# A change to a kernel

A Trainium2 kernel in Tile for eight cores. Each change is traced through the code before it is run; then its result is given, and at the end why.

## The inputs

From the reference program:

~~~python
D_MODEL = 1024
BATCH = 1
SEQ = 1024
DEPTH = 1
RET_HEADS = 8
RET_QK = 64
RET_V = 64
RET_WIDTH = RET_HEADS * RET_V
DIFF_HEADS = 4
DIFF_QK = 64
DIFF_V = 2 * DIFF_QK
DIFF_WIDTH = DIFF_HEADS * DIFF_V
MIX_WIDTH = RET_WIDTH + DIFF_WIDTH
W_RQ = RET_HEADS * RET_QK
W_RK = RET_HEADS * RET_QK
W_RV = RET_WIDTH
W_RG = RET_WIDTH
W_DQ = DIFF_HEADS * 2 * DIFF_QK
W_DK = DIFF_HEADS * 2 * DIFF_QK
W_DV = DIFF_WIDTH
IN_WIDTH = W_RQ + W_RK + W_RV + W_RG + W_DQ + W_DK + W_DV
IN_SPLITS = (W_RQ, W_RQ + W_RK, W_RQ + W_RK + W_RV, W_RQ + W_RK + W_RV + W_RG,
             W_RQ + W_RK + W_RV + W_RG + W_DQ, W_RQ + W_RK + W_RV + W_RG + W_DQ + W_DK)
CHUNK = 128
Q_BLOCK = 128
ROPE_BASE = 10000.0
SUBLN_EPS = 1e-5
LN_EPS = 1e-5
N_EXPERTS = 16
N_GROUPS = 4
EXPERTS_PER_GROUP = N_EXPERTS // N_GROUPS
TOP_K = 2
D_EXPERT = 512
ALPHA = (2 * DEPTH) ** 0.25
BETA = (8 * DEPTH) ** -0.25
N_MOD = 6
kernel_name = 'hybrid_retention_diffattn_moe_deepnorm_adaln'
~~~

The reference program's inputs, by name, type and shape, before any split over the cores:

~~~text
x: bfloat16 [1, 1024, 1024]
c: bfloat16 [1, 1024]
w_ada: bfloat16 [1, 1024, 6144]
b_ada: bfloat16 [1, 6144]
w_in: bfloat16 [1, 1024, 3584]
w_out: bfloat16 [1, 1024, 1024]
lambda_q1: bfloat16 [1, 64]
lambda_k1: bfloat16 [1, 64]
lambda_q2: bfloat16 [1, 64]
lambda_k2: bfloat16 [1, 64]
diff_subln: bfloat16 [1, 128]
ln_mix_g: bfloat16 [1, 1024]
ln_mix_b: bfloat16 [1, 1024]
ln_ffn_g: bfloat16 [1, 1024]
ln_ffn_b: bfloat16 [1, 1024]
router_w: bfloat16 [1024, 16]
router_b: bfloat16 [16]
w_gate: bfloat16 [1, 16, 1024, 512]
w_up: bfloat16 [1, 16, 1024, 512]
w_down: bfloat16 [1, 16, 512, 1024]
~~~

## The kernel

This version passes the check below. Parts that the changes do not touch are left out, as marked.

~~~python
import math
import ml_dtypes
import numpy as np
import concourse.bass as bass
import concourse.tile as tile
from concourse import mybir
BF = mybir.dt.bfloat16
F32 = mybir.dt.float32
OP = mybir.AluOpType
ACT = mybir.ActivationFunctionType
AX = mybir.AxisListType
ALL = ("core_a", "core_b", "hbm")
GROUPS = [list(range(8))]
# ... lines 14 to 16 left out
NB = 11
NA = 6
RND = 12582912.0
# ... lines 20 to 44 left out
def _consts():
    i = np.arange(128)
    ident = np.eye(128)
# ... lines 48 to 56 left out
    iota = np.broadcast_to(i[None, :], (128, 128))
# ... lines 58 to 60 left out
    thr = np.broadcast_to(thr, (128, 128))
    val = np.stack([np.broadcast_to(i[:, None], (128, 8)), np.broadcast_to(m[None, :], (128, 8)), np.ones((128, 8))], 2).reshape(128, 24)
    blki = np.broadcast_to(1.0 * np.arange(NB)[None, :], (128, NB))
    ahi = float(np.float32(ml_dtypes.bfloat16(ALPHA)))
    return np.concatenate([ident, perm, tri_ji, neg_ij, neg_ji, tri_strict, ones, iota, thr, ident * ahi, ident * (ALPHA - ahi),
                           val, blki, i[:, None] % 16], 1).astype(ml_dtypes.bfloat16)
def kernel(tc, ins, outs):
    nc = tc.nc
    out = outs[0]
    V, S, T, G = nc.vector, nc.scalar, nc.tensor, nc.gpsimd
    PSUM = bass.MemoryType.PSUM
    rope_d = nc.inline_tensor(_rope_tables(), name="rope_tables")
    const_d = nc.inline_tensor(_consts(), name="const_mats")
    with (
        tc.tile_pool(name="cst", bufs=1) as cst,
        tc.tile_pool(name="wk", bufs=2) as wk,
        tc.tile_pool(name="dr", bufs=1, space=bass.MemoryType.DRAM) as dr,
        tc.tile_pool(name="psA", bufs=2, space=PSUM) as psA,
        tc.tile_pool(name="psB", bufs=2, space=PSUM) as psB,
        tc.tile_pool(name="psC", bufs=1, space=PSUM) as psC,
    ):
        pid = nc.sync.partition_id()
        pid2 = nc.scalar.partition_id()
        xt = cst.tile([128, 1024], BF, name="xt")
        nc.sync.dma_start(out=xt[:], in_=ins["x"][0, :, :])
        c8 = cst.tile([8, 128], BF, name="c8")
        nc.scalar.dma_start(out=c8[:], in_=ins["c"][0, :].rearrange("(k p) -> k p", p=128))
        cm = cst.tile([128, CMW], BF, name="cm")
        nc.scalar.dma_start(out=cm[:, 0:128], in_=const_d[:, 0:128])
        ident, perm, tri, negij, negji, tris, onesm, iota, thr, idahi, idalo = (cm[:, 128 * a:128 * (a + 1)] for a in range(11))
        valc = cm[:, 1408:1432].rearrange("p (s c) -> p s c", c=3)
        blki = cm[:, 1432:1432 + NB]
        mod16 = cm[:, 1432 + NB:1433 + NB]
        wa1 = cst.tile([128, 8, 256], BF, name="wa1", tag="wa1")
        nc.sync.dma_start(out=wa1[:], in_=ins["w_ada"][0, :, bass.ds(pid * 256, 256)].rearrange("(k p) n -> p k n", p=128))
        ba = cst.tile([1, 768], BF, name="ba")
        nc.scalar.dma_start(out=ba[:, 0:256], in_=ins["b_ada"][0:1, bass.ds(pid2 * 256, 256)])
        nc.scalar.dma_start(out=ba[:, 256:768], in_=ins["b_ada"][0:1, bass.ds(pid2 * 512 + 2048, 512)])
        win = cst.tile([128, 8, 512], BF, name="win", tag="W8")
        w_in = ins["w_in"]
        def load_win(eng, dst, src):
            eng.dma_start(out=win[:, :, dst:dst + 64], in_=w_in[0, :, src].rearrange("(k p) n -> p k n", p=128))
        load_win(nc.sync, 128, bass.ds(pid * 64 + 2048, 64))
        load_win(nc.sync, 192, bass.ds(pid * 64 + 2560, 64))
        load_win(nc.sync, 0, bass.ds(pid * 64, 64))
        load_win(nc.sync, 64, bass.ds(pid * 64 + 512, 64))
        hd = nc.scalar.snap((pid2 // 2) * 128 + 3072)
        nc.scalar.dma_start(out=win[:, :, 384:512], in_=w_in[0, :, bass.ds(hd, 128)].rearrange("(k p) n -> p k n", p=128))
        load_win(nc.scalar, 320, bass.ds(pid2 * 64 + 1024, 64))
        load_win(nc.scalar, 256, bass.ds(pid2 * 64 + 1536, 64))
        mhalf = cst.tile([128, 8], F32, name="mhalf")
        G.memset(mhalf[:], -0.5)
        ones1b = cst.tile([1, 128], BF, name="ones1b")
        V.memset(ones1b[:], 1.0)
        def layer_norm_stats(src, name, n=128):
            st = wk.tile([128, 2, 6], F32, name=name + "_st", tag="bnst")
            for h in range(2):
                V.bn_stats(out=st[0:n, h, :], in_=src[0:n, h * 512:(h + 1) * 512])
            mv = wk.tile([128, 2], F32, name=name + "_mv", tag="bnmv")
            V.bn_aggr(out=mv[0:n, :], in_=st[0:n, :, :])
            rs = wk.tile([128, 1], F32, name=name + "_rs", tag="bnrs")
# ... lines 122 to 127 stand in the diff
                T.transpose(out=pt[:, k, :], in_=src_fn(k), identity=ident)
            S.copy(out=dst[:, 0:4, :], in_=pt[:, 0:4, :])
            V.tensor_copy(out=dst[:, 4:8, :], in_=pt[:, 4:8, :])
        mv, rs = layer_norm_stats(xt, "lnx")
        xn = wk.tile([128, 1024], BF, name="xn", tag="rowbf")
        V.tensor_scalar(out=xn[:], in0=xt[:], scalar1=mv[:, 0:1], scalar2=rs[:], op0=OP.subtract, op1=OP.mult)
        xT = cst.tile([128, 8, 128], BF, name="xT", tag="tr8")
        transpose8(lambda k: xn[:, k * 128:(k + 1) * 128], xT, "xTp")
        cT_ps = psC.tile([128, 8], BF, name="cT_ps", tag="sm")
        T.transpose(out=cT_ps[:], in_=c8[:], identity=ident[0:8, 0:8])
        cT = cst.tile([128, 8], F32, name="cT")
        V.tensor_copy(out=cT[:], in_=cT_ps[:])
        cth = cst.tile([128, 8], F32, name="cth")
        S.activation(out=cth[:], in_=cT[:], func=ACT.Tanh, scale=0.5)
        V.tensor_scalar(out=cth[:], in0=cth[:], scalar1=0.5, scalar2=0.5, op0=OP.mult, op1=OP.add)
        sc = cst.tile([128, 8], BF, name="sc")
        V.tensor_tensor(out=sc[:], in0=cT[:], in1=cth[:], op=OP.mult)
        mod1 = cst.tile([1, 256], F32, name="mod1")
        mp1 = psB.tile([1, 256], F32, name="mp1", tag="b")
        for k in range(8):
            T.matmul(out=mp1[:], lhsT=sc[:, k:k + 1], rhs=wa1[:, k, :], start=k == 0, stop=k == 7)
        V.tensor_tensor(out=mod1[:], in0=mp1[:], in1=ba[:, 0:256], op=OP.add)
# ... lines 150 to 153 left out
        wout = cst.tile([128, 8, 1024], BF, name="wout", tag="big2")
        wgu = cst.tile([128, 2, 16, 8, 64], BF, name="wgu")
        wd = cst.tile([128, 8, 1024], BF, name="wd")
# ... lines 157 to 159 left out
        with tc.collective(replica_groups=GROUPS, shared_outs=[hall[:], m1a[:]], sems=3) as cc:
            inc0 = cc.remote_dma_broadcast_einops(m1a[:], mod1[:], remote_sem=cc.sems[0], repeat="R p f -> S (R p) f")
            incs = []
            for h in range(2):
                incs.append(cc.remote_dma_broadcast_einops(
                    hall[:, :, 4 * h:4 * h + 4, :].rearrange("p r k t -> p r (k t)"),
                    xT[:, 4 * h:4 * h + 4, :].rearrange("p k t -> p (k t)"),
                    remote_sem=cc.sems[1 + h], repeat="R p f -> S p R f"))
            with tc.issue_after(cc.last_trigger.ins):
                for t in (cm[0:1, 128:129], rope[0:1, 0, 0:1], wa2[0:1, 0, 0:1]):
                    G.memset(t, 0.0)
            cc.wait_inc(cc.sems[0], inc0, acquire=[m1a[:]])
            for h in range(2):
                cc.wait_inc(cc.sems[1 + h], incs[h], acquire=[hall[:, :, 4 * h:4 * h + 4, :]])
        nc.sync.dma_start(out=wa2[:], in_=ins["w_ada"][0, :, bass.ds(pid * 512 + 2048, 512)].rearrange("(k p) n -> p k n", p=128))
        nc.sync.dma_start(out=cm[:, 128:CMW], in_=const_d[:, 128:CMW])
        nc.sync.dma_start(out=rope[:], in_=rope_d[bass.ds(pid, 1), :, :].rearrange("o p (a n) -> (o p) a n", a=2))
        subl = cst.tile([128, 1], BF, name="subl")
        rb = cst.tile([128, 16], BF, name="rb")
        rw = cst.tile([128, 8, 16], BF, name="rw")
        lq = cst.tile([128, 4, 64], BF, name="lq")
        gated = [wout[0:1, 0, 0:1], wgu[0:1, 0, 0, 0, 0:1], wgu[0:1, 1, 0, 0, 0:1], wgu[0:1, 0, 8, 0, 0:1], wgu[0:1, 1, 8, 0, 0:1], wd[0:1, 0, 0:1],
                 *(bc[nm][0:1, 0:1] for nm in bc), subl[0:1, 0:1], rb[0:1, 0:1], rw[0:1, 0, 0:1], lq[0:1, 0, 0:1]]
        def late_loads():
            nc.sync.dma_start(out=wout[:], in_=ins["w_out"][0, :, :].rearrange("(k p) n -> p k n", p=128))
            for nm in bc:
                nc.sync.dma_start(out=bc[nm][:], in_=ins[nm][0, :].partition_broadcast(128))
            nc.sync.dma_start(out=subl[:], in_=ins["diff_subln"][0, :].rearrange("(p o) -> p o", o=1))
            nc.sync.dma_start(out=rb[:], in_=ins["router_b"][:].partition_broadcast(128))
            nc.sync.dma_start(out=rw[:], in_=ins["router_w"][:, :].rearrange("(p k) n -> p k n", k=8))
            for a, nm in enumerate(("lambda_q1", "lambda_k1", "lambda_q2", "lambda_k2")):
                nc.sync.dma_start(out=lq[:, a, :], in_=ins[nm][0, :].partition_broadcast(128))
            for e in range(0, 16, 8):
                for c, nm in enumerate(("w_gate", "w_up")):
                    nc.sync.dma_start(out=wgu[:, c, e:e + 8, :, :], in_=ins[nm][0, e:e + 8, :, :].rearrange("e (p k) n -> p e k n", k=8))
            nc.sync.dma_start(out=wd[:], in_=ins["w_down"][0, :, :, :].rearrange("(j b) h n -> (b h) j n", b=2))
        id8 = cst.tile([8, 8], F32, name="id8")
        V.tensor_copy(out=id8[:], in_=ident[0:8, 0:8])
        sel8 = cst.tile([8, 8, 128], BF, name="sel8")
        V.tensor_copy(out=sel8[:], in_=id8[:].unsqueeze(2).broadcast_to([8, 8, 128]))
        mcp = psC.tile([128, 2, 8], F32, name="mcp", tag="sm")
        for b in range(2):
            T.matmul(out=mcp[:, b, :], lhsT=m1a[:, b * 128:(b + 1) * 128], rhs=id8[:], start=True, stop=True)
        mcv = mcp[:].rearrange("p b r -> p r b")
        sh1 = cst.tile([128, 8], BF, name="sh1")
        V.tensor_copy(out=sh1[:].rearrange("p (r b) -> p r b", b=2), in_=mcv[:, 0:4, :])
        sc1 = cst.tile([128, 8], F32, name="sc1")
        V.tensor_scalar(out=sc1[:].rearrange("p (r b) -> p r b", b=2), in0=mcv[:, 4:8, :], scalar1=1.0, scalar2=None, op0=OP.add)
        ws = cst.tile([128, 8, 512], BF, name="ws", tag="wsb")
        for k in range(8):
            V.tensor_scalar(out=ws[:, k, :], in0=win[:, k, :], scalar1=sc1[:, k:k + 1], scalar2=None, op0=OP.mult)
        bq_ps = psC.tile([128, 2], F32, name="bq_ps", tag="sm")
        for m in range(2):
            for k in range(8):
# ... lines 214 to 219 stand in the diff
        bv = cst.tile([1, 256], BF, name="bv")
        V.tensor_copy(out=bv[:], in_=bv_ps[:])
        bvb_ps = psC.tile([128, 256], F32, name="bvb_ps", tag="sm")
        T.matmul(out=bvb_ps[:], lhsT=ones1b[0:1, :], rhs=bv[0:1, :], start=True, stop=True)
        bvb = cst.tile([128, 256], BF, name="bvb")
        V.tensor_copy(out=bvb[:], in_=bvb_ps[:])
        E = mybir.EngineType
        man = tc.manual_schedule(engines={E.PE, E.DVE, E.Activation})
        man.__enter__()
        att = cst.tile([65, 4, 1024], BF, name="att", tag="f8")
        dqT, dkT, rqT, rkT = att[:, 0, :], att[:, 1, :], att[0:64, 2, :], att[0:64, 3, :]
        V.memset(dkT[64:65, :], 1.0)
# ... lines 232 to 234 left out
        rg = cst.tile([128, 8, 64], F32, name="rg")
        rgt = cst.tile([128, 8, 64], F32, name="rgt")
# ... lines 237 to 239 left out
        r1, r2 = rot[:, 0, :], rot[:, 1, :]
        sndR = cst.tile([128, 8, 64], BF, name="sndR")
        sndD = cst.tile([128, 8, 128], BF, name="sndD")
        HC = [slice(0, 512), slice(512, 1024)]
        def proj_qk(m):
            p = psA.tile([128, 1024], F32, name="pqk", tag="a")
            for kk in range(0, 8, 4):
                for h in range(2):
                    for k in range(kk, kk + 4):
                        T.matmul(out=p[:, HC[h]], lhsT=ws[:, k, m * 128:(m + 1) * 128],
                                 rhs=hall[:, 4 * h:4 * h + 4, k, :], start=k == 0, stop=k == 7)
            return p
        def proj_v(q):
            pv = psB.tile([128, 2, 256], F32, name="pv", tag="b")
            for a in range(2):
                for k in range(8):
                    T.matmul(out=pv[:, a, :], lhsT=hall[:, 2 * q + a, k, :], rhs=ws[:, k, 256:512], start=k == 0, stop=k == 7)
            V.tensor_tensor(out=va[:, 2 * q:2 * q + 2, 0:192], in0=pv[:, :, 64:256], in1=bvb[:, 64:256].unsqueeze(1).broadcast_to([128, 2, 192]), op=OP.add)
            V.tensor_tensor(out=rg[:, 2 * q:2 * q + 2, :], in0=pv[:, :, 0:64], in1=bvb[:, 0:64].unsqueeze(1).broadcast_to([128, 2, 64]), op=OP.add)
            S.activation(out=rgt[:, 2 * q:2 * q + 2, :], in_=rg[:, 2 * q:2 * q + 2, :], func=ACT.Tanh, scale=0.5)
        def scores(n):
            L = (n + 1) * 128
            sp = psA.tile([128, 1024], F32, name="sp", tag="a") if n > 3 else psB.tile([128, 512], F32, name="spb", tag="b")
            for c0 in range(0, L, 512):
                c1 = min(L, c0 + 512)
                last = c1 == L
                T.matmul(out=sp[:, c0:c1], lhsT=dqT[0:64, n * 128:L], rhs=dkT[0:64, c0:c1], start=True, stop=not last)
                if last:
                    T.matmul(out=sp[:, L - 128:L], lhsT=ident, rhs=negij, start=False, stop=True)
            V.tensor_reduce(out=mx[:, n:n + 1], in_=sp[:, 0:L], axis=AX.X, op=OP.max)
        def max_row(q):
            mrow = psC.tile([1, 256], F32, name="mrow", tag="sm")
            for a in range(2):
                T.matmul(out=mrow[0:1, a * 128:(a + 1) * 128], lhsT=mx[:, 2 * q + a:2 * q + a + 1], rhs=ident, start=True, stop=True)
            S.mul(out=dqT[64:65, q * 256:(q + 1) * 256], in_=mrow[0:1, :], mul=-1.0)
        def probs(n):
            L = (n + 1) * 128
            st = psA.tile([128, 1024], F32, name="stp", tag="a")
            for j in range(n + 1):
                T.matmul(out=st[:, j * 128:(j + 1) * 128], lhsT=dkT[:, j * 128:(j + 1) * 128], rhs=dqT[:, n * 128:L], start=True, stop=j < n)
            T.matmul(out=st[:, n * 128:L], lhsT=ident, rhs=negji, start=False, stop=True)
            S.activation(out=PT[:, n, 0:L], in_=st[:, 0:L], func=ACT.Exp)
        def weigh(n):
            po = psB.tile([128, 129], F32, name="po", tag="b")
            for j in range(n + 1):
                T.matmul(out=po[:], lhsT=PT[:, n, j * 128:(j + 1) * 128], rhs=va[:, j, 64:193], start=j == 0, stop=j == n)
            ri = wk.tile([128, 1], F32, name="ri", tag="ri")
            V.reciprocal(out=ri[:], in_=po[:, 128:129])
            V.tensor_scalar(out=sndD[:, n, :], in0=po[:, 0:128], scalar1=ri[:], scalar2=None, op0=OP.mult)
        pB = proj_qk(1)
        for h in range(2):
            V.tensor_scalar(out=dqT[0:64, HC[h]], in0=pB[0:64, HC[h]], scalar1=bq[0:64, 1:2], scalar2=0.125, op0=OP.add, op1=OP.mult)
            S.activation(out=dkT[0:64, HC[h]], in_=pB[64:128, HC[h]], func=ACT.Identity, bias=bq[64:128, 1:2])
        mod2 = cst.tile([1, 512], BF, name="mod2")
        mp2 = psC.tile([1, 512], F32, name="mp2", tag="sm")
        for k in range(8):
            T.matmul(out=mp2[:], lhsT=sc[:, k:k + 1], rhs=wa2[:, k, :], start=k == 0, stop=k == 7)
        V.tensor_tensor(out=mod2[:], in0=mp2[:], in1=ba[:, 256:768], op=OP.add)
        m2a = cst.tile([8, 512], BF, name="m2a")
        with tc.collective(replica_groups=GROUPS, shared_outs=[m2a[:]], sems=1) as cc:
            inc = cc.remote_dma_broadcast_einops(m2a[:], mod2[:], remote_sem=cc.sems[0], repeat="R p f -> S (R p) f")
            with tc.issue_after(cc.last_trigger.ins):
                for t in gated:
                    G.memset(t, 0.0)
            cc.wait_inc(cc.sems[0], inc, acquire=[m2a[:]])
        late_loads()
        pA = proj_qk(0)
        S.activation(out=qk[:], in_=pA[:], func=ACT.Identity, bias=bq[:, 0:1])
# ... lines 308 to 323 stand in the diff
        def mod_rows(a):
            for h in range(2):
                mb = psC.tile([128, 512], F32, name="mb", tag=("sm", "tr")[h])
# ... lines 327 to 350 stand in the diff
                T.matmul(out=st_ps[:, n, :], lhsT=kt[:, m, :], rhs=va[:, m, 0:64], start=m == 0, stop=m == n)
        stt = cst.tile([64, 7, 64], BF, name="stt")
        S.copy(out=stt[:], in_=st_ps[:])
        sm = cst.tile([128, 8, 128], BF, name="smask")
        for q in range(2):
            sps = psB.tile([128, 4, 128], F32, name="sps", tag="b")
            for a in range(4):
# ... lines 358 to 375 stand in the diff
        V.tensor_scalar(out=rs_[:], in0=rs_[:], scalar1=1.0 / 64, scalar2=None, op0=OP.mult)
        rc = cst.tile([128, 8, 64], F32, name="rc", tag="f2a")
        V.tensor_tensor(out=rc[:], in0=ro[:], in1=rs_[:].unsqueeze(2).broadcast_to([128, 8, 64]), op=OP.subtract)
        weigh(2)
        probs(4)
        rq2 = cst.tile([128, 8, 64], F32, name="rq2", tag="f2b")
        S.activation(out=rq2[:], in_=rc[:], func=ACT.Square)
        weigh(3)
        probs(5)
        rv_ = wk.tile([128, 8], F32, name="rvar", tag="rvar")
        V.tensor_reduce(out=rv_[:], in_=rq2[:], axis=AX.X, op=OP.add)
        V.tensor_scalar(out=rv_[:], in0=rv_[:], scalar1=1.0 / 64, scalar2=EPS, op0=OP.mult, op1=OP.add)
        G.tensor_tensor(out=rv_[:], in0=rv_[:], in1=mhalf[:, 0:8], op=OP.pow)
        weigh(4)
        V.tensor_tensor(out=rc[:], in0=rc[:], in1=rv_[:].unsqueeze(2).broadcast_to([128, 8, 64]), op=OP.mult)
        V.tensor_tensor(out=sndR[:], in0=rc[:], in1=rg[:], op=OP.mult)
        probs(6)
        weigh(5)
        probs(7)
        weigh(6)
        weigh(7)
# ... lines 397 to 399 left out
        with tc.collective(replica_groups=GROUPS, shared_outs=[rcvR[:], rcvD[:]], sems=2) as cc:
            inc = cc.remote_dma_broadcast_einops(rcvR[:], sndR[:], remote_sem=cc.sems[1], rearrange="R p S f -> S p R f")
            inc2 = cc.remote_dma_broadcast_einops(rcvD[:], sndD[:], remote_sem=cc.sems[0], rearrange="R p S f -> S p R f")
            cc.wait_inc(cc.sems[1], inc, acquire=[rcvR[:]])
            cc.wait_inc(cc.sems[0], inc2, acquire=[rcvD[:]])
        lp = wk.tile([128, 2, 64], F32, name="lp", tag="lp")
        V.tensor_tensor(out=lp[:], in0=lq[:, 0:4:2, :], in1=lq[:, 1:4:2, :], op=OP.mult)
        ls = wk.tile([128, 2], F32, name="ls", tag="ls")
        V.tensor_reduce(out=ls[:], in_=lp[:], axis=AX.X, op=OP.add)
        S.activation(out=ls[:], in_=ls[:], func=ACT.Exp)
        nlam = cst.tile([128, 1], F32, name="nlam")
        V.tensor_tensor(out=nlam[:], in0=ls[:, 1:2], in1=ls[:, 0:1], op=OP.subtract)
        V.tensor_scalar(out=nlam[:], in0=nlam[:], scalar1=-(0.8 - 0.6), scalar2=None, op0=OP.add)
        sub8 = cst.tile([128, 1], F32, name="sub8")
        V.tensor_scalar(out=sub8[:], in0=subl[:], scalar1=0.8, scalar2=None, op0=OP.mult)
        rr = rcvD[:].rearrange("p (h c) f -> p h c f", c=2)
        df = cst.tile([128, 4, 128], F32, name="df", tag="f2a")
        V.scalar_tensor_tensor(out=df[:], in0=rr[:, :, 1, :], scalar=nlam[:], in1=rr[:, :, 0, :], op0=OP.mult, op1=OP.add)
        dsq = cst.tile([128, 4, 128], F32, name="dsq", tag="f2b")
        S.activation(out=dsq[:], in_=df[:], func=ACT.Square)
        dv_ = wk.tile([128, 4], F32, name="dvar", tag="dvar")
        V.tensor_reduce(out=dv_[:], in_=dsq[:], axis=AX.X, op=OP.add)
        V.tensor_scalar(out=dv_[:], in0=dv_[:], scalar1=1.0 / 128, scalar2=EPS, op0=OP.mult, op1=OP.add)
        G.tensor_tensor(out=dv_[:], in0=dv_[:], in1=mhalf[:, 0:4], op=OP.pow)
        dfb = cst.tile([128, 4, 128], BF, name="dfb")
        for j in range(4):
            V.tensor_scalar(out=dfb[:, j, :], in0=df[:, j, :], scalar1=dv_[:, j:j + 1], scalar2=None, op0=OP.mult)
        catT = cst.tile([128, 8, 128], BF, name="catT", tag="tr8")
        ctp = psC.tile([128, 4, 128], BF, name="ctp", tag="sm")
        for k in range(4):
            T.transpose(out=ctp[:, k, :], in_=rcvR[:, 2 * k:2 * k + 2, :].rearrange("p r f -> p (r f)"), identity=ident)
        S.copy(out=catT[:, 0:4, :], in_=ctp[:])
# ... lines 432 to 445 stand in the diff
        split = ((V, slice(0, 512)), (V, slice(512, 1024)))
        mv, rs = layer_norm_stats(pm, "ln1")
        for h in range(2):
            cs = slice(h * 512, (h + 1) * 512)
            V.scalar_tensor_tensor(out=t1[:, cs], in0=pm[:, cs], scalar=mv[:, 0:1], in1=bc["ln_mix_g"][:, cs], op0=OP.subtract, op1=OP.mult)
        for e, cs in split:
            e.scalar_tensor_tensor(out=x1[:, cs], in0=t1[:, cs], scalar=rs[:], in1=bc["ln_mix_b"][:, cs], op0=OP.mult, op1=OP.add)
        x1b = cst.tile([128, 1024], BF, name="x1b")
        S.copy(out=x1b[:], in_=x1)
        mv, rs = layer_norm_stats(x1, "ln2")
        for e, cs in split:
            e.scalar_tensor_tensor(out=t1[:, cs], in0=x1[:, cs], scalar=mv[:, 0:1], in1=modb[:, 2, cs], op0=OP.subtract, op1=OP.mult)
        for e, cs in split:
            e.scalar_tensor_tensor(out=h2[:, cs], in0=t1[:, cs], scalar=rs[:], in1=modb[:, 1, cs], op0=OP.mult, op1=OP.add)
        hd = dr.tile([1024, 1024], BF, name="h2_dram")
        with tc.collective(replica_groups=GROUPS, shared_outs=[hd[:]], sems=1) as cc:
            inc = cc.remote_dma_broadcast_einops(hd[:], h2[:], remote_sem=cc.sems[0], repeat="R p f -> S (R p) f")
            cc.wait_inc(cc.sems[0], inc, acquire=[hd[:]])
        h2T = cst.tile([128, 8, 128], BF, name="h2T", tag="tr8")
# ... lines 465 to 473 stand in the diff
        S.activation(out=pr[:].rearrange("p a b -> p (a b)"), in_=lg[:], func=ACT.Exp, bias=nm[:])
        pp = wk.tile([128, 4, 6], F32, name="pp", tag="pp")
        V.tensor_tensor(out=pp[:, :, 0:3], in0=pr[:, :, 0:3], in1=pr[:, :, 1:4], op=OP.add)
        V.tensor_tensor(out=pp[:, :, 3:5], in0=pr[:, :, 0:2], in1=pr[:, :, 2:4], op=OP.add)
        V.tensor_tensor(out=pp[:, :, 5:6], in0=pr[:, :, 0:1], in1=pr[:, :, 3:4], op=OP.add)
        gs = wk.tile([128, 8], F32, name="gs", tag="gs")
        V.memset(gs[:, 4:8], -1.0)
        V.tensor_reduce(out=gs[:, 0:4], in_=pp[:], axis=AX.X, op=OP.max)
# ... lines 482 to 487 stand in the diff
        goh = wk.tile([128, 4], F32, name="goh", tag="goh")
        V.tensor_scalar(out=goh[:], in0=iota[:, 0:4], scalar1=gf[:], scalar2=None, op0=OP.is_equal)
        meta = cst.tile([128, 8], BF, name="meta")
        V.tensor_copy(out=meta[:, 0:4], in_=goh[:])
        V.tensor_tensor(out=pr[:], in0=pr[:], in1=goh[:].unsqueeze(2).broadcast_to([128, 4, 4]), op=OP.mult)
        pl = wk.tile([128, 8], F32, name="pl", tag="pl")
        V.memset(pl[:, 4:8], -1.0)
# ... lines 495 to 503 stand in the diff
        ma = cst.tile([128, 8, 8], BF, name="ma")
        with tc.collective(replica_groups=GROUPS, shared_outs=[ma[:]], sems=1) as cc:
            inc = cc.remote_dma_broadcast_einops(ma[:], meta[:], remote_sem=cc.sems[0], repeat="R p f -> S p R f")
            cc.wait_inc(cc.sems[0], inc, acquire=[ma[:]])
        oha = ma[:, :, 0:4]
        rk = psC.tile([128, 9, 4], F32, name="rk", tag="sm")
        T.matmul(out=rk[:, 0:8, :], lhsT=tris, rhs=oha, start=True, stop=False)
        T.matmul(out=rk[:, 8, :], lhsT=onesm, rhs=ma[:, 0, 0:4], start=False, stop=False)
        for s in range(8):
            hi = 8 if s == 0 else 9
            if s + 1 < 9:
                T.matmul(out=rk[:, s + 1:hi, :], lhsT=onesm, rhs=ma[:, s, 0:4].unsqueeze(1).broadcast_to([128, hi - s - 1, 4]), start=False, stop=s == 7)
        cmpt = wk.tile([128, 4, 32], F32, name="cmpt", tag="cmpt")
        V.tensor_tensor(out=cmpt[:].rearrange("p g (h m) -> p g h m", m=8),
                        in0=rk[:, 8, :].unsqueeze(1).unsqueeze(3).broadcast_to([128, 4, 4, 8]),
                        in1=thr.rearrange("p (g h m) -> p g h m", g=4, m=8), op=OP.is_gt)
        Bg = cst.tile([128, 4], F32, name="Bg")
        V.tensor_reduce(out=Bg[:], in_=cmpt[:], axis=AX.X, op=OP.add)
        pt_ = wk.tile([128, 8, 4], F32, name="pt_", tag="pt_")
        V.scalar_tensor_tensor(out=pt_[:], in0=Bg[:].unsqueeze(1).broadcast_to([128, 8, 4]), scalar=128.0, in1=rk[:, 0:8, :], op0=OP.mult, op1=OP.add)
        V.tensor_tensor(out=pt_[:], in0=pt_[:], in1=oha, op=OP.mult)
        pos = wk.tile([128, 8], F32, name="pos", tag="pos")
# ... lines 526 to 565 stand in the diff
        xbT2 = cst.tile([128, 2, 8, 128], BF, name="xbT2", tag="rope")
        xbs, xbT, hes = [], {}, {}
        xball = cst.tile([128, 8, 1024], BF, name="xball", tag="big1")
        xd = dr.tile([1024, 1024], BF, name="x1_dram")
# ... lines 570 to 581 stand in the diff
        for b in range(NB):
            c, o = (0, b) if b < NA else (1, b - NA)
            nc.sync.dma_start(out=ixo[16 * o:16 * o + 16, c:c + 1], in_=gdr[bass.ds(pid * 16, 16), b:b + 1])
        xo0 = cst.tile([16 * NA, 1024], BF, name="xo0", tag="f2a")
        xo1 = cst.tile([16 * (NB - NA), 1024], BF, name="xo1", tag="f2b")
        G.indirect_dma_start(out=xo0[:], out_offset=None, in_=xd[:], in_offset=bass.IndirectOffsetOnAxis(ap=ixo[0:16 * NA, 0:1], axis=0), bounds_check=1023, oob_is_err=False)
        G.indirect_dma_start(out=xo1[:], out_offset=None, in_=xd[:], in_offset=bass.IndirectOffsetOnAxis(ap=ixo[0:16 * (NB - NA), 1:2], axis=0), bounds_check=1023, oob_is_err=False)
        sumsel = cst.tile([128, 8, 128], BF, name="sumsel", tag="tr8")
        m16 = cst.tile([128, 1], F32, name="m16")
        V.tensor_copy(out=m16[:], in_=mod16)
        for b in range(8):
            V.tensor_scalar(out=sumsel[:, b, :], in0=iota, scalar1=float(16 * b), scalar2=m16[:], op0=OP.subtract, op1=OP.is_equal)
        ys = [cst.tile([128, NA, 1024], BF, name="ysA", tag="big0"), cst.tile([128, NB - NA, 1024], BF, name="ysB", tag="f10")]
        rv = [cst.tile([128, NA, 1024], BF, name="rvA", tag="big2"), cst.tile([128, NB - NA, 1024], BF, name="rvB", tag="f8")]
        fo = [cst.tile([128, NA, 1024], BF, name="foA", tag="big1"), cst.tile([128, NB - NA, 1024], BF, name="foB", tag="W8")]
# ... lines 597 to 599 left out
        def send_rows(cc, i, c, lo, hi):
            return cc.remote_dma_broadcast_einops(rv[c][:, lo:hi, :], ys[c][:, lo:hi, :], remote_sem=cc.sems[i], rearrange="R (S i) b f -> S (R i) b f")
        def exchange(c, lo, hi):
            with tc.collective(replica_groups=GROUPS, shared_outs=[rv[c][:, lo:hi, :]], sems=1) as cc:
                inc = send_rows(cc, 0, c, lo, hi)
                cc.wait_inc(cc.sems[0], inc, acquire=[rv[c][:, lo:hi, :]])
        def sum_rows(c, lo, hi):
            rows = 16 * (NB - NA if c else NA)
            if lo == 0:
                pzs[c] = psA.tile([128, 1024], F32, name="pz", tag="a")
            for h in range(2):
                if lo == 0:
                    T.matmul(out=pzs[c][0:rows, HC[h]], lhsT=idahi[0:rows, 0:rows], rhs=xo[c][:, HC[h]], start=True, stop=False)
                    T.matmul(out=pzs[c][0:rows, HC[h]], lhsT=idalo[0:rows, 0:rows], rhs=xo[c][:, HC[h]], start=False, stop=False)
                for b in range(lo, hi):
                    T.matmul(out=pzs[c][0:rows, HC[h]], lhsT=sumsel[:, b, 0:rows], rhs=rv[c][:, b, HC[h]], start=False, stop=16 * b + 16 == rows)
        def last_norm(c):
            rows = 16 * (NB - NA if c else NA)
            mv, rs = layer_norm_stats(pzs[c], f"ln3{c}", rows)
            t2 = cst.tile([128, 1024], F32, name="t2", tag="wa1")
            fins[c] = wk.tile([128, 1024], BF, name="fin", tag="rowbf")
            V.scalar_tensor_tensor(out=t2[0:rows, :], in0=pzs[c][0:rows, :], scalar=mv[0:rows, 0:1], in1=bc["ln_ffn_g"][0:rows, :], op0=OP.subtract, op1=OP.mult)
            V.scalar_tensor_tensor(out=fins[c][0:rows, :], in0=t2[0:rows, :], scalar=rs[0:rows, :], in1=bc["ln_ffn_b"][0:rows, :], op0=OP.mult, op1=OP.add)
        def send_final(cc, i, c):
            rows = 16 * (NB - NA if c else NA)
            return cc.remote_dma_broadcast_einops(fo[c][:], fins[c][0:rows, :], remote_sem=cc.sems[i], repeat="R (b i) f -> S (R i) b f", sizes={"i": 16})
        def store(c, lo, hi):
            for b in range(lo, hi):
                o = c * NA + b
                st = G.indirect_dma_start(out=out[0, :, :], out_offset=bass.IndirectOffsetOnAxis(ap=sidx[:, o:o + 1], axis=0),
                                          in_=fo[c][:, b, :], in_offset=None, bounds_check=1023, oob_is_err=False)
                tc.declare_no_dep(st.ins, group="stores", reason="the slots of a block hold different tokens")
                tc.add_to_no_dep_group("stores", st.ins)
# ... lines 633 to 636 left out
        def block_GU(b):
            pg = psB.tile([128, 2, 4, 64], F32, name="pg", tag="b")
            for k in range(8):
                T.matmul(out=pg[:], lhsT=xbT[b][:, k, :], rhs=wgu[:, :, bass.ds(grp[b] * 4, 4), k, :], start=k == 0, stop=k == 7)
            sg = wk.tile([128, 4, 64], F32, name="sg", tag="sg")
            S.activation(out=sg[:], in_=pg[:, 0, :, :], func=ACT.Silu)
            he = wk.tile([128, 4, 64], BF, name="he", tag="he")
            for j in range(4):
                V.scalar_tensor_tensor(out=he[:, j, :], in0=sg[:, j, :], scalar=iv[:, 3 + j, b:b + 1], in1=pg[:, 1, j, :], op0=OP.mult, op1=OP.mult)
# ... lines 646 to 654 left out
            py = psA.tile([128, 1024], F32, name="py", tag="a")
# ... lines 656 to 665 left out
        for b in range(NB):
# ... lines 667 to 682 left out
            if b == 9:
                with tc.collective(replica_groups=GROUPS, shared_outs=[fo[0][:], rv[1][:, 0:3, :]], sems=2) as cc:
                    inc0 = send_final(cc, 0, 0)
                    inc1 = send_rows(cc, 1, 1, 0, 3)
                    cc.wait_inc(cc.sems[0], inc0, acquire=[fo[0][:]])
                    cc.wait_inc(cc.sems[1], inc1, acquire=[rv[1][:, 0:3, :]])
# ... lines 689 to 696 left out
        with tc.collective(replica_groups=GROUPS, shared_outs=[fo[1][:]], sems=1) as cc:
            inc = send_final(cc, 0, 1)
            cc.wait_inc(cc.sems[0], inc, acquire=[fo[1][:]])
        store(1, 0, NB - NA)
        man.__exit__(None, None, None)
~~~

## The check

Each version is built for the chip and then run in the instruction-level simulator with its race detector on. The run must end, and the outputs must be finite and agree with the reference within bounds. A version can fail by a data race, a semaphore race, a deadlock, NaN or inf, wrong values, a read of memory that it has not written, or a refusal by the build. The simulator fills memory that was never written with NaN and refuses most reads of bytes that still belong to an earlier tile. Tile gives a tile its slot at its first write; tiles of one tag take their slots in the order in which the code first writes them, while other ready work may be reordered; a deadlock over slots is found when the kernel is built.

## Change 1, to the kernel above

~~~diff
--- before.py
+++ after.py
@@ -122,6 +122,10 @@
             V.tensor_scalar(out=rs[0:n, :], in0=mv[0:n, 1:2], scalar1=EPS, scalar2=None, op0=OP.add)
             G.tensor_tensor(out=rs[0:n, :], in0=rs[0:n, :], in1=mhalf[0:n, 0:1], op=OP.pow)
             return mv, rs
+        def keep_warm(n):
+            w = psA.tile([128, 512], F32, name="warm", tag="a")
+            for _ in range(n):
+                T.matmul(out=w[:], lhsT=ident, rhs=win[:, 0, :], start=True, stop=True)
         def transpose8(src_fn, dst, name):
             pt = psC.tile([128, 8, 128], BF, name=name, tag="tr")
             for k in range(8):
@@ -214,6 +218,7 @@
                 T.matmul(out=bq_ps[:, m:m + 1], lhsT=win[:, k, m * 128:(m + 1) * 128], rhs=sh1[:, k:k + 1], start=k == 0, stop=k == 7)
         bq = cst.tile([128, 2], F32, name="bq")
         V.tensor_copy(out=bq[:], in_=bq_ps[:])
+        keep_warm(7)
         bv_ps = psC.tile([1, 256], F32, name="bv_ps", tag="sm")
         for k in range(8):
             T.matmul(out=bv_ps[:], lhsT=sh1[:, k:k + 1], rhs=win[:, k, 256:512], start=k == 0, stop=k == 7)
@@ -308,16 +313,15 @@
         proj_v(0)
         scores(0)
         scores(1)
+        scores(2)
+        proj_v(1)
+        scores(3)
+        scores(4)
         pSw = psA.tile([128, 1024], F32, name="pSw", tag="a")
         for h in range(2):
             T.matmul(out=pSw[:, HC[h]], lhsT=perm, rhs=qk[:, HC[h]], start=True, stop=True)
         G.tensor_tensor(out=r1, in0=qk[:], in1=rope[:, 0, :], op=OP.mult)
         V.tensor_tensor(out=r2, in0=pSw[:], in1=rope[:, 1, :], op=OP.mult)
-        proj_v(1)
-        scores(2)
-        scores(3)
-        V.tensor_tensor(out=rkT, in0=r1[64:128, :], in1=r2[64:128, :], op=OP.add)
-        V.tensor_tensor(out=rqT, in0=r1[0:64, :], in1=r2[0:64, :], op=OP.add)
         max_row(0)
         proj_v(2)
         modb = cst.tile([128, 4, 1024], BF, name="modb", tag="W8")
@@ -327,24 +331,27 @@
                 T.matmul(out=mb[:], lhsT=sel8[:, 2 * a + h, :], rhs=m2a[:], start=True, stop=True)
                 S.activation(out=modb[:, a, HC[h]], in_=mb[:], func=ACT.Copy, bias=1.0 if a == 2 else 0.0)
         mod_rows(0)
+        scores(5)
+        proj_v(3)
+        V.tensor_tensor(out=rkT, in0=r1[64:128, :], in1=r2[64:128, :], op=OP.add)
+        V.tensor_tensor(out=rqT, in0=r1[0:64, :], in1=r2[0:64, :], op=OP.add)
+        max_row(1)
+        scores(6)
         mod_rows(3)
-        scores(4)
-        scores(5)
-        max_row(1)
+        for k in range(8):
+            (G if k < 3 else V).tensor_tensor(out=wout[:, k, :], in0=wout[:, k, :], in1=modb[:, 0, :], op=OP.mult)
+        G.tensor_scalar(out=rgt[:], in0=rgt[:], scalar1=0.5, scalar2=0.5, op0=OP.mult, op1=OP.add)
+        G.tensor_tensor(out=rg[:], in0=rg[:], in1=rgt[:], op=OP.mult)
         kt_ps = psC.tile([128, 8, 64], BF, name="kt_ps", tag="tr")
         for n in range(7):
             T.transpose(out=kt_ps[:, n, :], in_=rkT[:, n * 128:(n + 1) * 128], identity=ident[0:64, 0:64])
         kt = cst.tile([128, 7, 64], BF, name="kt")
         S.copy(out=kt[:], in_=kt_ps[:, 0:7, :])
-        for k in range(8):
-            (G if k < 3 else V).tensor_tensor(out=wout[:, k, :], in0=wout[:, k, :], in1=modb[:, 0, :], op=OP.mult)
-        proj_v(3)
+        scores(7)
+        max_row(2)
+        probs(0)
+        probs(1)
         mod_rows(1)
-        mod_rows(2)
-        G.tensor_scalar(out=rgt[:], in0=rgt[:], scalar1=0.5, scalar2=0.5, op0=OP.mult, op1=OP.add)
-        G.tensor_tensor(out=rg[:], in0=rg[:], in1=rgt[:], op=OP.mult)
-        scores(6)
-        scores(7)
         st_ps = psB.tile([64, 7, 64], F32, name="st_ps", tag="b")
         for n in range(7):
             for m in range(n + 1):
@@ -358,18 +365,16 @@
                 n = 4 * q + a
                 T.matmul(out=sps[:, a, :], lhsT=rkT[:, n * 128:(n + 1) * 128], rhs=rqT[:, n * 128:(n + 1) * 128], start=True, stop=True)
             V.tensor_tensor(out=sm[:, 4 * q:4 * q + 4, :], in0=sps[:], in1=tri.unsqueeze(1).broadcast_to([128, 4, 128]), op=OP.mult)
-        max_row(2)
         max_row(3)
-        probs(0)
-        probs(1)
+        weigh(0)
+        weigh(1)
+        mod_rows(2)
         ro = psC.tile([128, 8, 64], F32, name="ro", tag="tr")
         for n in range(8):
             T.matmul(out=ro[:, n, :], lhsT=sm[:, n, :], rhs=va[:, n, 0:64], start=True, stop=n == 0)
             if n:
                 T.matmul(out=ro[:, n, :], lhsT=rqT[:, n * 128:(n + 1) * 128], rhs=stt[:, n - 1, :], start=False, stop=True)
         probs(2)
-        weigh(0)
-        weigh(1)
         probs(3)
         rs_ = wk.tile([128, 8], F32, name="rsum", tag="rsum")
         V.tensor_reduce(out=rs_[:], in_=ro[:], axis=AX.X, op=OP.add)
@@ -432,14 +437,20 @@
         dtp = psC.tile([128, 4, 128], BF, name="dtp", tag="tr")
         for j in range(4):
             T.transpose(out=dtp[:, j, :], in_=dfb[:, j, :], identity=ident)
-        V.tensor_scalar(out=catT[:, 4:8, :], in0=dtp[:], scalar1=sub8[:], scalar2=None, op0=OP.mult)
+        last = V.tensor_scalar(out=catT[:, 4:8, :], in0=dtp[:], scalar1=sub8[:], scalar2=None, op0=OP.mult)
+        with tc.issue_after(last.ins):
+            for k in range(8):
+                V.tensor_tensor(out=wd[:, k, :], in0=wd[:, k, :], in1=modb[:, 3, :], op=OP.mult)
         pm = psA.tile([128, 1024], F32, name="pm", tag="a")
         for h in range(2):
-            cs = slice(h * 512, (h + 1) * 512)
-            T.matmul(out=pm[:, cs], lhsT=idahi, rhs=xt[:, cs], start=True, stop=False)
-            T.matmul(out=pm[:, cs], lhsT=idalo, rhs=xt[:, cs], start=False, stop=False)
-            for k in range(8):
-                T.matmul(out=pm[:, cs], lhsT=catT[:, k, :], rhs=wout[:, k, cs], start=False, stop=k == 7)
+            T.matmul(out=pm[:, HC[h]], lhsT=idahi, rhs=xt[:, HC[h]], start=True, stop=False)
+            T.matmul(out=pm[:, HC[h]], lhsT=idalo, rhs=xt[:, HC[h]], start=False, stop=False)
+        for h in range(2):
+            for k in range(4):
+                T.matmul(out=pm[:, HC[h]], lhsT=catT[:, k, :], rhs=wout[:, k, HC[h]], start=False, stop=False)
+        for h in range(2):
+            for k in range(4, 8):
+                T.matmul(out=pm[:, HC[h]], lhsT=catT[:, k, :], rhs=wout[:, k, HC[h]], start=False, stop=k == 7)
         xt1 = cst.tile([128, 2, 1024], F32, name="xt1", tag="f10")
         x1, t1 = xt1[:, 0, :], xt1[:, 1, :]
         h2 = wk.tile([128, 1024], BF, name="h2", tag="rowbf")
@@ -465,9 +476,9 @@
         transpose8(lambda k: h2[:, k:1024:8], h2T, "h2Tp")
         lg_ps = psC.tile([128, 16], F32, name="lg_ps", tag="sm")
         for k in range(8):
-            T.matmul(out=lg_ps[:], lhsT=h2T[:, k, :], rhs=rw[:, k, :], start=k == 0, stop=k == 7)
-        lg = wk.tile([128, 16], F32, name="lg", tag="lg")
-        V.tensor_tensor(out=lg[:], in0=lg_ps[:], in1=rb[:], op=OP.add)
+            T.matmul(out=lg_ps[:], lhsT=h2T[:, k, :], rhs=rw[:, k, :], start=k == 0, stop=False)
+        T.matmul(out=lg_ps[:], lhsT=ones1b[0:1, :], rhs=rb[0:1, :], start=False, stop=True)
+        lg = lg_ps
         nm = wk.tile([128, 1], F32, name="nm", tag="nm")
         V.tensor_reduce(out=nm[:], in_=lg[:], axis=AX.X, op=OP.max, negate=True)
         pr = cst.tile([128, 4, 4], F32, name="pr")
@@ -482,6 +493,8 @@
         gm = wk.tile([128, 8], F32, name="gm", tag="gm")
         V.max(out=gm[:], in_=gs[:])
         gi = wk.tile([128, 8], mybir.dt.uint32, name="gi", tag="gi")
+        den = wk.tile([128, 1], F32, name="den", tag="den")
+        V.reciprocal(out=den[:], in_=gm[:, 0:1])
         V.max_index(out=gi[:], in_max=gm[:], in_values=gs[:])
         gf = wk.tile([128, 1], F32, name="gf", tag="gf")
         V.tensor_copy(out=gf[:], in_=gi[:, 0:1])
@@ -495,9 +508,6 @@
         V.tensor_reduce(out=pl[:, 0:4], in_=pr[:].rearrange("p g j -> p j g"), axis=AX.X, op=OP.add)
         t8 = wk.tile([128, 8], F32, name="t8", tag="t8")
         V.max(out=t8[:], in_=pl[:])
-        den = wk.tile([128, 1], F32, name="den", tag="den")
-        V.tensor_tensor(out=den[:], in0=t8[:, 0:1], in1=t8[:, 1:2], op=OP.add)
-        V.reciprocal(out=den[:], in_=den[:])
         sel = wk.tile([128, 4], F32, name="sel", tag="sel")
         V.tensor_scalar(out=sel[:], in0=pl[:, 0:4], scalar1=t8[:, 1:2], scalar2=den[:], op0=OP.is_ge, op1=OP.mult)
         V.tensor_tensor(out=meta[:, 4:8], in0=sel[:], in1=pl[:, 0:4], op=OP.mult)
@@ -526,40 +536,39 @@
         V.tensor_reduce(out=pos[:], in_=pt_[:], axis=AX.X, op=OP.add)
         bk_ = wk.tile([128, 8], F32, name="bk_", tag="bk_")
         V.tensor_scalar(out=bk_[:], in0=pos[:], scalar1=1.0 / 128, scalar2=63.5 / 128, op0=OP.mult, op1=OP.subtract)
-        V.tensor_scalar(out=bk_[:], in0=bk_[:], scalar1=RND, scalar2=None, op0=OP.add)
-        V.tensor_scalar(out=bk_[:], in0=bk_[:], scalar1=RND, scalar2=None, op0=OP.subtract)
-        rr_ = wk.tile([128, 8], F32, name="rr_", tag="rr_")
+        V.tensor_scalar(out=bk_[:], in0=bk_[:], scalar1=RND, scalar2=RND, op0=OP.add, op1=OP.subtract)
+        rr_ = wk.tile([128, 8], BF, name="rr_", tag="rr_")
         V.scalar_tensor_tensor(out=rr_[:], in0=bk_[:], scalar=-128.0, in1=pos[:], op0=OP.mult, op1=OP.add)
         ohr = cst.tile([128, 8, 128], BF, name="ohr", tag="tr8")
-        for s in range(8):
-            V.tensor_scalar(out=ohr[:, s, :], in0=iota, scalar1=rr_[:, s:s + 1], scalar2=None, op0=OP.is_equal)
+        V.tensor_tensor(out=ohr[:], in0=iota.unsqueeze(1).broadcast_to([128, 8, 128]), in1=rr_[:].unsqueeze(2).broadcast_to([128, 8, 128]), op=OP.is_equal)
         boh = wk.tile([128, 8, NB], BF, name="boh", tag="boh")
         V.tensor_tensor(out=boh[:], in0=blki.unsqueeze(1).broadcast_to([128, 8, NB]), in1=bk_[:].unsqueeze(2).broadcast_to([128, 8, NB]), op=OP.is_equal)
         rB = cst.tile([128, 8, 7, NB], BF, name="rB")
         V.tensor_tensor(out=rB[:, :, 0:3, :], in0=valc.unsqueeze(3).broadcast_to([128, 8, 3, NB]), in1=boh[:].unsqueeze(2).broadcast_to([128, 8, 3, NB]), op=OP.mult)
+        ip = psC.tile([128, 3, NB], F32, name="ip", tag="sm")
+        for s in range(8):
+            T.matmul(out=ip[:], lhsT=ohr[:, s, :], rhs=rB[:, s, 0:3, :], start=s == 0, stop=s == 7)
+        iv = cst.tile([128, 7, NB], F32, name="iv")
+        V.tensor_copy(out=iv[:, 0:3, :], in_=ip[:])
+        gidx = cst.tile([128, NB], mybir.dt.uint32, name="gidx")
+        sidx = cst.tile([128, NB], mybir.dt.uint32, name="sidx")
+        V.scalar_tensor_tensor(out=gidx[:], in0=iv[:, 1, :], scalar=128.0, in1=iv[:, 0, :], op0=OP.mult, op1=OP.add)
         V.tensor_tensor(out=rB[:, :, 3:7, :], in0=ma[:, :, 4:8].unsqueeze(3).broadcast_to([128, 8, 4, NB]), in1=boh[:].unsqueeze(2).broadcast_to([128, 8, 4, NB]), op=OP.mult)
+        ig = psC.tile([128, 4, NB], F32, name="ig", tag="sm")
+        for s in range(8):
+            T.matmul(out=ig[:], lhsT=ohr[:, s, :], rhs=rB[:, s, 3:7, :], start=s == 0, stop=s == 7)
+        V.tensor_copy(out=iv[:, 3:7, :], in_=ig[:])
+        keep_warm(10)
+        tf = wk.tile([128, NB], F32, name="tf", tag="tf")
+        V.scalar_tensor_tensor(out=tf[:], in0=iv[:, 1, :], scalar=128.0, in1=iv[:, 0, :], op0=OP.mult, op1=OP.add)
+        V.tensor_scalar(out=tf[:], in0=tf[:], scalar1=4096.0, scalar2=None, op0=OP.add)
+        V.scalar_tensor_tensor(out=sidx[:], in0=iv[:, 2, :], scalar=-4096.0, in1=tf[:], op0=OP.mult, op1=OP.add)
         gb = wk.tile([1, NB, 3], F32, name="gb", tag="gb")
         V.tensor_tensor(out=gb[:], in0=blki[0:1, :].unsqueeze(2).broadcast_to([1, NB, 3]), in1=Bg[0:1, 1:4].unsqueeze(1).broadcast_to([1, NB, 3]), op=OP.is_ge)
         gbs = wk.tile([1, NB], F32, name="gbs", tag="gbs")
         V.tensor_reduce(out=gbs[:], in_=gb[:], axis=AX.X, op=OP.add)
         gbi = cst.tile([1, 12], mybir.dt.int32, name="gbi")
         V.tensor_copy(out=gbi[:, 0:NB], in_=gbs[:])
-        ip = psC.tile([128, 7, NB], F32, name="ip", tag="sm")
-        for s in range(8):
-            T.matmul(out=ip[:], lhsT=ohr[:, s, :], rhs=rB[:, s, :, :], start=s == 0, stop=s == 7)
-        iv = cst.tile([128, 7, NB], F32, name="iv")
-        V.tensor_copy(out=iv[:], in_=ip[:])
-        gidx = cst.tile([128, NB], mybir.dt.uint32, name="gidx")
-        sidx = cst.tile([128, NB], mybir.dt.uint32, name="sidx")
-        tf = wk.tile([128, NB], F32, name="tf", tag="tf")
-        V.scalar_tensor_tensor(out=tf[:], in0=iv[:, 1, :], scalar=128.0, in1=iv[:, 0, :], op0=OP.mult, op1=OP.add)
-        V.tensor_copy(out=gidx[:], in_=tf[:])
-        V.tensor_scalar(out=tf[:], in0=tf[:], scalar1=4096.0, scalar2=None, op0=OP.add)
-        V.scalar_tensor_tensor(out=tf[:], in0=iv[:, 2, :], scalar=-4096.0, in1=tf[:], op0=OP.mult, op1=OP.add)
-        last = V.tensor_copy(out=sidx[:], in_=tf[:])
-        with tc.issue_after(last.ins):
-            for k in range(8):
-                V.tensor_tensor(out=wd[:, k, :], in0=wd[:, k, :], in1=modb[:, 3, :], op=OP.mult)
         _, grp = nc.values_load_multi_w_load_instructions(
             gbi[0:1, 0:NB], engines=[mybir.EngineType.PE], min_val=0, max_val=3,
             skip_runtime_bounds_check_because="a count of three comparisons lies in 0..3")
@@ -570,12 +579,13 @@
         xbx = cst.tile([128, NB - 8, 1024], BF, name="xbx", tag="wsb")
         for b in range(NB):
             xb = xball[:, b, :] if b < 8 else xbx[:, b - 8, :]
-            G.indirect_dma_start(out=xb, out_offset=None, in_=hd[:], in_offset=bass.IndirectOffsetOnAxis(ap=gidx[:, b:b + 1], axis=0),
+            last_gather = G.indirect_dma_start(out=xb, out_offset=None, in_=hd[:], in_offset=bass.IndirectOffsetOnAxis(ap=gidx[:, b:b + 1], axis=0),
                                  bounds_check=1023, oob_is_err=False)
             xbs.append(xb)
-        with tc.collective(replica_groups=GROUPS, shared_outs=[xd[:]], sems=1) as cc:
-            inc = cc.remote_dma_broadcast_einops(xd[:], x1b[:], remote_sem=cc.sems[0], repeat="R p f -> S (R p) f")
-            cc.wait_inc(cc.sems[0], inc, acquire=[xd[:]])
+        with tc.issue_after(last_gather.ins):
+            with tc.collective(replica_groups=GROUPS, shared_outs=[xd[:]], sems=1) as cc:
+                inc = cc.remote_dma_broadcast_einops(xd[:], x1b[:], remote_sem=cc.sems[0], repeat="R p f -> S (R p) f")
+                cc.wait_inc(cc.sems[0], inc, acquire=[xd[:]])
         gdr = dr.tile([128, NB], mybir.dt.uint32, name="gidx_dram")
         nc.sync.dma_start(out=gdr[:], in_=gidx[:])
         ixo = cst.tile([128, 2], mybir.dt.uint32, name="ixo")
~~~

### Trace

1. Hunks, in order.
   - a: new helper `keep_warm(n)`: a psA tile "warm" [128,512] F32, tag "a", written by n matmuls that read `ident` and `win[:, 0, :]`.
   - b: `keep_warm(7)` after `bq`.
   - c: `scores`, `proj_v`, `pSw`, and the `rkT`/`rqT` adds reordered (psA "a", psB "b").
   - d: `mod_rows`, `max_row`, the `wout` scaling, the `rg` gating, `kt`, `probs(0..1)` reordered (psC "sm"/"tr").
   - e: `weigh(0..1)` and `mod_rows(2)` moved before `ro` (psC "tr").
   - f: `wd` scaling moved up under `issue_after`; `pm` matmuls regrouped.
   - g: router bias added by a one-row matmul; `lg = lg_ps`.
   - h: `den` from `gm[:, 0:1]`.
   - i: index build: fused RND, BF `rr_`, one-op `ohr`, `ip` split into `ip` and `ig`, direct uint32 outputs, `keep_warm(10)`.
   - j: the `xd` collective placed under `issue_after(last_gather.ins)`.

2. Hunk a, shape and banks. psA "a" slots are [128,1024] F32, 4 KiB, two banks each, times two. psB has two banks, and psC has tags "sm" and "tr", one each. That makes 4+2+2 = 8. "warm" is 2 KiB and fits an "a" slot. Each matmul has K=128, M=128, N=512, one bank, with start=True. The data is never read, so overwriting is harmless; the trips share one engine, and the Trainium skill's PSUM page says MATMULs land in issue order.

3. Hunk b, first call. `win` is `cst.tile([128, 8, 512], BF, name="win", tag="W8")`, and every column range is loaded: 0, 64, 128, 192, 256, 320 with width 64, and 384:512. The bytes read at `win[:, 0, :]` are all written. `bv_ps` reads `win` right after, so the tile is still live. This call closes.

4. Hunk i, second call. `keep_warm(10)` stands after `V.tensor_copy(out=iv[:, 3:7, :], in_=ig[:])` and reads the same `win[:, 0, :]`. Who owns tag "W8" at that point? Pool `cst` has bufs=1. `modb = cst.tile([128, 4, 1024], BF, name="modb", tag="W8")` is made between `proj_v(2)` and `mod_rows(0)`. Its first write is `S.activation(out=modb[:, a, HC[h]], ...)` for a=0, h=0. Sizes: `win` is 8*512*2 = 8192 bytes and `modb` is 4*1024*2 = 8192 bytes, one slot. A later `foB` has the same tag again.

5. Can `modb` take the slot? A tile's release depends on all its accessors. Before the change the last printed reader of `win` was the `bv_ps` loop, ahead of `modb`. After it, the ten matmuls of `keep_warm(10)` are accessors as well. So the first `modb` write waits for the release of `win`, and that release waits for the tenth warm matmul.

6. Can the warm matmul run first? `man = tc.manual_schedule(engines={E.PE, E.DVE, E.Activation})` is entered before `att` and left after `weigh(7)`; the `modb` write lies inside it, `keep_warm(10)` behind it, so the PE keeps the written order as far as `weigh(7)` but not up to the warm matmuls. Written ahead of the warm matmuls are the `pm` matmuls with `rhs=wout[:, k, HC[h]]`. Those need `wout` scaled by `in1=modb[:, 0, :]`, which needs the `modb` write. Closed loop, with the order of tag "a" that step 7 gives: `modb` write → release of `win` → warm matmuls → the earlier "a" tiles such as `stp` → PE order inside the region → psC slots held by the mod rows → `modb` write.

7. Would freer PE ordering rescue it? The warm inputs `ident` and `win` are ready early, but the warm tile is of tag "a", whose tiles are first written in code order. `pm` is an earlier "a" tile and `py` a later one. The warm first write must follow that of `pm`. The first `pm` write itself reads only `xt`, but the two "a" slots must pass on: the slot of `pm` or of the tile before it must be free. Tiles such as `stp` from `probs` precede it. The mod rows also use psC tags that `ro` and `kt_ps` follow. This order of tag "a", with the written PE order inside the region, settles the matter. Is `win` rebound to another tile? No printed line does so.

8. Hunk c. `pSw` now follows `scores(4)`, and `qk` is made before both. `proj_v(1)` writes `va` 2:4. `rkT` and `rqT` are written after `r1`, `r2` and before `kt_ps`, `sps` and `ro`. `scores` reads only `dqT`/`dkT`, ready earlier. Closes.

9. Hunk d. `max_row(0)` needs `mx` 0 and 1; `max_row(1)` needs 2 and 3; `max_row(2)` comes after `scores(4)` and `scores(5)`; `max_row(3)` after `scores(7)`. `probs(0)` and `probs(1)` need row 64 of `dqT` for 0:256, written by `max_row(0)`. The `rg` gating comes after `proj_v(3)`, so all eight `rgt` slices exist. `PT` is declared in left-out lines, so its tag cannot be examined.

10. Hunk e. `weigh(0)` and `weigh(1)` read `PT` 0 and 1 and `va` 0 and 1, all written. `mod_rows(2)` uses "tr" for h=1 after `kt_ps` was copied and before `ro`, and each `mb` is drained by its own activation. Closes.

11. Hunk f. `modb[:, 3, :]` is written by `mod_rows(3)`, and `wd` is loaded by `late_loads()`. `pm`: each bank gets one start=True, then k=0..3, then 4..7 with stop at 7. The two halves lie in different banks, so a start in one does not clear the other.

12. Hunk g. `ones1b[0:1, :]` is [1,128] and `rb[0:1, :]` is [1,16], giving [128,16], both BF in SBUF. The readers of `lg` are Vector and Scalar, which may read PSUM. Hunk h: `gm[:, 0]` is the largest pair sum over six pairs of the chosen group, which equals the top two added; rounding aside, it is the old `den`.

13. Hunk i values. `rr_` is 0..127, exact in bf16. Adding RND and then subtracting it in fp32 rounds as before. `ip` is [128,3,11] = 132 bytes; `ig` takes "sm" after `iv[:, 0:3, :]` is copied. `gidx` = 128*iv1 + iv0, at most 1023, a whole number. `sidx` gives the token for a filled row and 4096 for an empty one, outside `bounds_check=1023` as before.

14. Hunk j. The collective reads `x1b` and writes `xd`; its send is issued behind the last gather, and the gathers do not read `xd`. No loop appears there.

15. Weighing. The reorderings and arithmetic close. The read of `win` in `keep_warm(10)` holds tag "W8" past the first write of `modb`, while the order of tag "a", with the PE order inside the region, puts work that waits for the `modb` write before that read. This holds on every schedule. A stale read would need the slot to be handed over before its last accessor, which the release rule excludes, so the expected failure is a slot deadlock found while the kernel is built.

Verdict before the run: it deadlocks (chance of passing: 3 in 100).

### Result

The version deadlocked.

~~~text
concourse.bass_interp.DeadlockException: Deadlock detected!
Tile modb_462 (needed by I-465, InstActivation from kernel.py::332) is waiting for a slot of tag 'W8' of pool 'cst' (bufs=1); all of that tag's slots are held by win_126.
Tile mrow_496 (needed by I-497, InstMatmult from kernel.py::278) is waiting for a slot of tag 'sm' of pool 'psC' (bufs=1); all of that tag's slots are held by mb_463.
If the tiles on a line above must be live at the same time, raise bufs= for their tag or give some of them another tag.
Core 0, ins I-468, InstActivation from kernel.py::332 deadlocked waiting for instruction I-465, InstActivation from kernel.py::332 to start in instruction I-468
Core 0, ins I-493, InstActivation from kernel.py::264 deadlocked waiting for instruction I-468, InstActivation from kernel.py::332 to start in instruction I-493
Core 0, ins I-498, InstMatmult from kernel.py::278 deadlocked waiting for instruction I-497, InstMatmult from kernel.py::278 to start in instruction I-498
Core 0, ins I-499, InstActivation from kernel.py::279 deadlocked waiting for instruction I-497, InstMatmult from kernel.py::278 to complete in instruction I-499
Core 0, ins I-499, InstActivation from kernel.py::279 deadlocked waiting for instruction I-498, InstMatmult from kernel.py::278 to complete in instruction I-499
Core 0, ins I-499, InstActivation from kernel.py::279 deadlocked waiting for instruction I-493, InstActivation from kernel.py::264 to start in instruction I-499
Core 0, ins I-501, InstMatmult from kernel.py::271 deadlocked waiting for instruction I-498, InstMatmult from kernel.py::278 to start in instruction I-501
Core 0, ins I-502, InstMatmult from kernel.py::271 deadlocked waiting for instruction I-501, InstMatmult from kernel.py::271 to start in instruction I-502
Core 0, ins I-503, InstMatmult from kernel.py::273 deadlocked waiting for instruction I-502, InstMatmult from kernel.py::271 to start in instruction I-503
[cut]
~~~

## Trying a fix

Steps 4 to 6 found it: `modb_462` waits at I-465 for 'W8', held by `win_126` until `keep_warm(10)`. The 'sm' wait on `mb_463` follows from it. The warm matmuls need a written operand whose slot nobody inherits; `xt`, already read by `pm`, serves both calls.

~~~diff
--- before.py
+++ after.py
@@ -126,5 +126,5 @@
             w = psA.tile([128, 512], F32, name="warm", tag="a")
             for _ in range(n):
-                T.matmul(out=w[:], lhsT=ident, rhs=win[:, 0, :], start=True, stop=True)
+                T.matmul(out=w[:], lhsT=ident, rhs=xt[:, 0:512], start=True, stop=True)
         def transpose8(src_fn, dst, name):
             pt = psC.tile([128, 8, 128], BF, name=name, tag="tr")
~~~

With `xt` as operand, the last printed reader of `win` is the `bv_ps` loop, so `modb` can take 'W8'. `xt` is bf16, fully loaded at the start, and 512 columns still fill one bank. No printed tile shares its slot. The remaining risk lies in what the deadlock hid: the new PE and Vector order, the left-out tag of `PT`, the direct uint32 outputs and the regrouped router arithmetic. The trace closed these, so passing is likely. Chance of passing: 86 in 100.

The patched version passed the check.

The run confirms that the late read of `win` was the fault, and that nothing hidden behind it fails the check; the patched version was not run on a chip. The patch cures the fault and keeps both `keep_warm` calls and their counts. It gives up nothing the change set out to do. Only `keep_warm(10)` needed another operand, so passing the operand per call would also mend it. The operand's slot need not be one that nobody inherits: a tile whose successor is first written after the last warm read would do too. The trace had closed the listed risks except the tag of `PT`, which step 9 left open. No run tested the other hunks alone.

## Why change 1 failed

The rule that decides the case is that a slot passes on only after every accessor of the tile that holds it, and with bufs=1 the tag has no other slot; it comes from Tile's release rule and the code's tags. The order of first writes of tag "a", joined to the written order on PE inside `tc.manual_schedule`, leaves no way round it.

On a chip. The build stops while the instructions are being ordered, so no program exists and nothing reaches a chip.

The trace in hindsight. The forecast was right. Steps 4 to 7 decided it. The message reports the PE stall at the `max_row` tile that waits for tag "sm". The chain ends in the same unreleased `win`.

Step 7 was no side argument: the order of tag "a" is what holds the warm matmuls back. Two uses of "only" are too strong: in step 7 the first `pm` write also reads `idahi`, and in step 8 `scores` also reads `ident` and `negij`. All three are columns of `cm`, loaded before, so neither slip changes the verdict. Step 9 left `PT` open on left-out lines. The pass of the patched version closes the doubts about the reordering for the simulator.

To carry over. When a change adds a late read of an early tile, check whether a later tile must take its slot (with bufs=1, the next tile of the tag) and whether the added read must wait for that later tile's first write, by data, by a kept engine order, or by slots and the order in which tiles of a tag are first written. If both hold, neither can go first; even a dummy operand prolongs the slot's hold.
